# A change to a kernel

A Trainium2 kernel in Tile. Each change is traced through the code before it is run; then its result is given, and at the end why.

## The inputs

From the reference program:

~~~python
D_MODEL = 1024
BATCH = 1
SEQ = 512
DEPTH = 2
D_MIX = D_MODEL
N_MIXERS = 4
G_WIDTH = D_MIX // N_MIXERS
HEAD_DIM = 64
N_GROUP_HEADS = G_WIDTH // HEAD_DIM
D_FF = 2816
RMS_EPS = 1e-6
POOL_WINDOWS = (2, 4, 8, 16)
POOL_CH = G_WIDTH // len(POOL_WINDOWS)
RWKV_HEADS = N_GROUP_HEADS
RWKV_N = HEAD_DIM
RWKV_W_RANK = 64
RWKV_A_RANK = 32
RWKV_G_RANK = 64
RWKV_SIZES = (G_WIDTH, G_WIDTH, G_WIDTH, RWKV_W_RANK, RWKV_A_RANK, RWKV_G_RANK)
RWKV_COLS = sum(RWKV_SIZES)
RWKV_LN_EPS = 64e-5
NSA_HEADS = N_GROUP_HEADS
NSA_CMP_LEN = 32
NSA_CMP_STRIDE = 16
NSA_CMP_HIDDEN = 128
NSA_SEL_BLOCK = 64
NSA_TOP_N = 16
NSA_WINDOW = 512
NSA_QBLK = 64
NSA_FORCE_BONUS = 1e4
NSA_NEG = -1e9
NSA_SIZES = (G_WIDTH,) + (HEAD_DIM,) * 6 + (3 * NSA_HEADS,)
NSA_COLS = sum(NSA_SIZES)
CONV_WIDTH = 3
CONV_COLS = 3 * G_WIDTH
P_SIZES = (G_WIDTH, RWKV_COLS, NSA_COLS, CONV_COLS)
P_TOTAL = sum(P_SIZES)
kernel_name = "hybrid_parallel_heads_block"
~~~

The reference program's inputs, by name, type and shape:

~~~text
x: float32 [1, 512, 1024]
ffn1_norm: float32 [2, 1024]
ffn1_w_gate: float32 [2, 1024, 2816]
ffn1_w_up: float32 [2, 1024, 2816]
ffn1_w_down: float32 [2, 2816, 1024]
mix_norm: float32 [2, 1024]
w_in: float32 [2, 1024, 2604]
pool_w: float32 [2, 4, 64, 64]
pool_scale: float32 [2, 256]
rwkv_mu: float32 [2, 928]
rwkv_w0: float32 [2, 256]
rwkv_w_up: float32 [2, 64, 256]
rwkv_a0: float32 [2, 256]
rwkv_a_up: float32 [2, 32, 256]
rwkv_g_up: float32 [2, 64, 256]
rwkv_k_k: float32 [2, 256]
rwkv_k_a: float32 [2, 256]
rwkv_r_k: float32 [2, 4, 64]
rwkv_ln_w: float32 [2, 256]
rwkv_ln_b: float32 [2, 256]
nsa_q_norm: float32 [2, 64]
nsa_k_norm: float32 [2, 3, 64]
nsa_cmp_pos: float32 [2, 32, 64]
nsa_cmp_k_w1: float32 [2, 2048, 128]
nsa_cmp_k_w2: float32 [2, 128, 64]
nsa_cmp_v_w1: float32 [2, 2048, 128]
nsa_cmp_v_w2: float32 [2, 128, 64]
conv_w: float32 [2, 3, 256]
w_out: float32 [2, 1024, 1024]
ffn2_norm: float32 [2, 1024]
ffn2_w_gate: float32 [2, 1024, 2816]
ffn2_w_up: float32 [2, 1024, 2816]
ffn2_w_down: float32 [2, 2816, 1024]
~~~

## The kernel

This version passes the check below. Parts that the changes do not touch are left out, as marked.

~~~python
import math
from contextlib import ExitStack
import numpy as np
import concourse.bass as bass
import concourse.tile as tile
from concourse import mybir
from concourse._compat import with_exitstack
F32 = mybir.dt.float32
F32R = mybir.dt.float32r
I32 = mybir.dt.int32
AF = mybir.ActivationFunctionType
ALU = mybir.AluOpType
AX = mybir.AxisListType
PSUM = bass.MemoryType.PSUM
P = 128
DEPTH = 2
D = 1024
S = 512
FF = 2816
NF = FF // P
NFH = NF // 2
NCH = D // P
HD = 64
C = 64
NC = S // C
NEG = -1e9
RMS_EPS = 1e-6
LN_EPS = 64e-5
DECAY = math.exp(-0.5)
GELU_A = 0.044715
GELU_B = math.sqrt(2.0 / math.pi)
SHIFTED = ["L0", "L1", "k0", "r0", "v0", "k1", "r1", "v1"]
NAMES = "L0 L1 k0 r0 v0 KV k1 r1 v1 KS q0 q1 VS a0 a1 c0 u0 b0 c1 u1 b1".split()
NT = len(NAMES)
def _layout(entries):
    off, pos = {}, 0
    for name, width in entries:
        off[name] = (pos, width)
        pos += width
    return off, pos
CST, NCST = _layout([
# ... lines 42 to 44 left out
VEC, NVEC = _layout([
# ... lines 46 to 48 left out
MAT, NMAT = _layout([("wg", 256), ("aup", 256), ("pw", 256), ("w2k", 128), ("w2v", 64)])
def _constants():
    c = np.zeros((P, NCST), np.float32)
    def put(name, a):
        o, w = CST[name]
        c[:, o:o + w] = np.asarray(a, np.float32).reshape(P, w)
# ... lines 55 to 81 left out
    put("sl", np.broadcast_to(np.tile(slopes, 4)[None], (P, 16)))
    return c
class Net:
    PRI = (0, 0, 300, 2000, 3000)
    def __init__(self, ctx, tc):
        self.ctx, self.tc, self.nc = ctx, tc, tc.nc
        pool = lambda name, bufs, **kw: ctx.enter_context(tc.tile_pool(name=name, bufs=bufs, **kw))
        self.cst = pool("cst", 1)
        self.vp = pool("vp", 2)
        self.hp = pool("hp", 1)
# ... lines 92 to 95 left out
        self.ps = pool("ps", 1, space=PSUM)
        self.dr = pool("dr", 1, space=bass.MemoryType.DRAM)
        self.n = 0
    def nm(self, s):
        self.n += 1
        return f"{s}_{self.n}"
    def psum(self, tag, bufs):
        return self.ps.tile([P, 512], F32, tag=tag, name=self.nm(tag), bufs=bufs)
    def pd(self):
        return self.psum("d", 2)
    def pr(self):
        return self.psum("r", 2)
    def pn(self):
        return self.psum("n", 2)
    def tmp(self):
        return self.tp.tile([P, 520], F32, tag="t", name=self.nm("t"))
    def small(self, n, tag, dt=F32, bufs=2):
        return self.sm.tile([P, n], dt, tag=tag, name=self.nm(tag), bufs=bufs)
    def constants(self, cst):
        t = self.cst.tile([P, NCST], F32, tag="cst", name="cst")
        self.nc.sync.dma_start(t, cst)
        self.c = {k: t[:, o:o + w] for k, (o, w) in CST.items()}
        self.ident = self.c["ident"]
    def zeros(self):
        zero = self.tmp()
        self.nc.gpsimd.memset(zero, 0.0)
        self.adram = self.dr.tile([P, 1040], F32, tag="a", name="adram")
        self.tdram = self.dr.tile([2, P, 1040], F32, tag="t", name="tdram")
        for k in range(2):
            for q in range(2):
                self.nc.sync.dma_start(self.tdram[k, 64 * q:64 * q + 64].rearrange("b (s w) -> (b s) w", w=520), zero)
    def vectors(self, vec):
        nc = self.nc
        v = self.vp.tile([P, NVEC], F32, tag="vec", name=self.nm("vec"))
        nc.sync.dma_start(v, vec)
        self.v = {k: v[:, o:o + w] for k, (o, w) in VEC.items()}
    def derive(self, mat):
        nc = self.nc
        m = self.vp.tile([P, NMAT], F32, tag="mat", name=self.nm("mat"), bufs=1)
        nc.sync.dma_start(m, mat)
        d = self.vp.tile([P, 24], F32, tag="der", name=self.nm("der"))
        self.m = {k: m[:, o:o + w] for k, (o, w) in MAT.items()}
        self.om = d[:, 0:8]
        nc.vector.tensor_scalar(self.om, self.v["mu"], -1.0, 1.0, ALU.mult, ALU.add)
# ... lines 140 to 158 left out
        for _ in range(3):
# ... lines 160 to 162 left out
    def wload(self, src, n):
        w = self.wst.tile([P, 2048], F32, tag="w", name=self.nm("w"))
        self.nc.sync.dma_start(w[:, :n], src)
        return w
    def split(self, w, n):
        hi = self.wsp.tile([P, 1024], F32R, tag="wh", name=self.nm("wh"))
        lo = self.wsp.tile([P, 1024], F32R, tag="wl", name=self.nm("wl"))
        self.cut(hi[:, :n], lo[:, :n], w)
        return hi, lo
    def cut(self, hi, lo, w):
        self.nc.scalar.copy(hi, w)
        self.nc.vector.tensor_sub(lo, w, hi.bitcast(F32))
    def mm3(self, ps, wh, wl, xh, xl, n, first=True, last=True, order=None):
        for i, k in enumerate(order or range(n)):
            sl = slice(k * P, (k + 1) * P)
            self.nc.tensor.matmul(ps, wh[:, sl], xh[:, k], start=(first and i == 0), stop=False)
            self.nc.tensor.matmul(ps, wh[:, sl], xl[:, k], start=False, stop=False)
            self.nc.tensor.matmul(ps, wl[:, sl], xh[:, k], start=False, stop=(last and i == n - 1))
    def feed(self, c, g, h, square=True):
        nc = self.nc
        x = self.x[:, c]
        nc.scalar.activation(h[0][:, c], x, AF.Copy, scale=g[:, c:c + 1])
        nc.vector.scalar_tensor_tensor(h[1][:, c], x, g[:, c:c + 1], h[0][:, c].bitcast(F32), ALU.mult, ALU.subtract)
        if square:
            self.square(c)
    def square(self, c):
        nc = self.nc
        x = self.x[:, c]
        if c == 0:
            nc.scalar.activation(self.sq, x, AF.Square)
            return
        t = self.tmp()[:, :S]
        nc.scalar.activation(t, x, AF.Square)
        (nc.vector if c % 2 else nc.gpsimd).tensor_add(self.sq, self.sq, t)
    def htiles(self, pool):
        return [pool.tile([P, NCH, S], F32R, tag=t, name=self.nm(t)) for t in ("hh", "hl")]
    def stats(self):
        nc = self.nc
        st = self.psum("c", 1)
        for i in range(4):
            nc.tensor.matmul(st[:, i:i + 1], self.sq[:, i * P:(i + 1) * P], self.c["ones"], start=True, stop=True)
        v = self.small(4, "nv")
        nc.vector.tensor_scalar(v, st[:, 0:4], 1.0 / D, RMS_EPS, ALU.mult, ALU.add)
        y = self.small(4, "ny")
        self.rsqrt(v, y, [P, 4])
        self.inv = y
    def spread(self):
        nc = self.nc
        y = self.inv
        bc = self.psum("o", 1)
        for i in range(4):
            nc.tensor.transpose(bc[:, i * P:(i + 1) * P], y[:, i:i + 1].to_broadcast([P, P]), self.ident)
        self.rs = self.vp.tile([P, S], F32, tag="rs", name=self.nm("rs"), bufs=1)
        nc.scalar.copy(self.rs, bc)
    def gateup(self, wgu, ff):
        if self.pre:
            ws, self.pre = self.pre, None
            return ws
        w = self.wload(wgu[:, ff], 2048)
        return [self.split(w[:, o:o + 1024], 1024) for o in (0, 1024)]
    def act(self, ah, al, pg, pu):
        nc = self.nc
        t = self.tmp()[:, :S]
        nc.vector.tensor_mul(t, pg, self.rs)
        th = self.tmp()[:, :S]
        nc.scalar.activation(th, t, AF.Tanh, scale=0.5)
        nc.vector.scalar_tensor_tensor(th, th, 1.0, t, ALU.add, ALU.mult)
        nc.vector.tensor_mul(th, th, pu)
        nc.scalar.copy(ah, th)
        nc.gpsimd.tensor_sub(al, th, ah.bitcast(F32))
    def ffn(self, h, wgu, wd, g, spill):
        nc = self.nc
        nh = None
        with self.tc.tile_pool(name=self.nm("ap"), bufs=1) as ap:
            for half in range(2):
                ah = ap.tile([P, NFH, S], F32R, tag="ah", name=self.nm("ah"))
                al = ap.tile([P, NFH, S], F32R, tag="al", name=self.nm("al"))
# ... lines 240 to 279 left out
    def mix(self, h, win, wout, cmpk, cmpv, g):
# ... lines 281 to 283 left out
        def tilep(i):
# ... lines 285 to 297 left out
            else:
# ... lines 299 to 302 left out
                self.mp = self.mes.enter_context(self.tc.tile_pool(name=self.nm("mp"), bufs=1))
# ... lines 304 to 309 left out
        hp = self.hes.enter_context(self.tc.tile_pool(name=self.nm("h2"), bufs=1))
# ... lines 311 to 323 left out
    def open_x(self):
        self.xes = ExitStack()
        xp = self.xes.enter_context(self.tc.tile_pool(name=self.nm("xp"), bufs=1))
        self.sq = xp.tile([P, S], F32, tag="sq", name=self.nm("sq"))
        xp.tile([P, 72], F32, tag="gap", name=self.nm("gap"))
        self.x = xp.tile([P, NCH, S], F32, tag="x", name=self.nm("x"))
    def mt(self, name, shape, dt=F32, bufs=None):
        kw = {} if bufs is None else {"bufs": bufs}
        return self.mp.tile(shape, dt, tag=name, name=self.nm(name), **kw)
    def homes(self):
        self.L0 = self.mt("L0", [P, S])
        self.uring()
        for n in ("cblk0", "cblk1", "q0", "q1"):
            self.mt(n, [P, S])
        self.mt("T32", [P, 256], bufs=2)
    def yt(self, c):
        t = self.mt({0: "cblk0", 1: "cblk1", 6: "q0", 7: "q1"}[c], [P, S])
        self.y[c] = t
        return t
    def mixers(self, tilep, cmpk, cmpv):
# ... lines 344 to 348 left out
        PR = self.PRI
        raw = {}
        st = {}
        def at(off, fn, *a):
            save = self.tc.cur_priority
            self.tc.cur_priority = p0 + off
            r = fn(*a)
            self.tc.cur_priority = save
            return r
        def take(i, ps):
            n = NAMES[i]
            if n in SHIFTED:
                sh[n] = self.shift(ps, i)
            else:
                t = self.ring() if n in ("VS", "KV") else self.mt(n, [P, S])
                nc.vector.tensor_mul(t, ps, self.rs)
                raw[n] = t
            if "L0" in sh and "L1" in sh and "rw" not in st:
                st["rw"] = Rwkv(self, sh)
            for j in range(2):
                if all(n in sh for n in ("L0", "L1", f"k{j}", f"r{j}", f"v{j}")) and j not in st:
                    st[j] = 1
                    st["rw"].prep(j)
            if n == "KV":
                st["cmp"] = self.compress(self.cmp_blocks(raw[n]), cmpk, cmpv)
            if all(n in raw for n in ("KV", "q0", "q1", "KS", "VS")) and "L1" in sh and "u" not in st:
                st["u"] = at(PR[1], self.nsa, raw, sh["L1"], st["cmp"]) if PR[1] else self.nsa(raw, sh["L1"], st["cmp"])
        first = [tilep(i) for i in range(2)]
        for i in range(2):
            take(i, first[i])
        for i in range(2, 13):
            take(i, tilep(i))
        rw = st["rw"]
        units = st["u"]
        at(PR[0], rw.solve)
        late = self.conv(1, tilep, 18)
        def filler():
            for j in range(2):
                self.pool(j, tilep(13 + j))
            for piece in self.conv(0, tilep, 15):
                piece()
        at(PR[4], filler)
        def chain(g):
            for _ in rw.chain(g):
                pass
            rw.out(g)
        for k, _ in enumerate(units):
            if k in (1, 3, 5):
                at(PR[4] + 10 * k, late[k // 2])
            if k == 5:
                self.yh = self.hp.tile([P, NCH, S], F32R, tag="hh", name=self.nm("yh"))
                self.yl = self.hp.tile([P, NCH, S], F32R, tag="hl", name=self.nm("yl"))
        at(PR[2], chain, 0)
        at(PR[2] + 200, chain, 1)
        for c in (0, 1, 6, 7, 4, 5):
            at(PR[4] + 100, self.put, c, slice(0, S), self.y[c])
        self.tc.cur_priority = p0 + 10000
    def put(self, c, sl, src):
        self.nc.scalar.copy(self.yh[:, c, sl], src)
        self.nc.vector.tensor_sub(self.yl[:, c, sl], src, self.yh[:, c, sl].bitcast(F32))
    def ring(self):
        return self.mt("s", [P, S], bufs=7)
    def rring(self):
        return self.mt("s", [P, S], F32R, bufs=7)
    def uring(self):
        return self.mt("u", [P, 16 + S], bufs=3)
    def shift(self, ps, i):
        nc = self.nc
        name = NAMES[i]
        mi = SHIFTED.index(name)
        p = self.tmp()[:, :S]
        nc.vector.tensor_mul(p, ps, self.rs)
        m = self.tmp()
        nc.gpsimd.memset(m[:, 0:1], 0.0)
        nc.scalar.activation(m[:, 1:S + 1], p, AF.Copy, scale=self.v["mu"][:, mi:mi + 1])
        if name[0] == "L":
            t = self.L0 if name == "L0" else self.mt(name, [P, S])
        else:
            if name[0] == "v":
                vt = self.mt(name, [P, C + S])
                t = vt[:, C:]
                if name == "v0":
                    self.v0 = vt
                    nc.gpsimd.memset(vt[:, 0:C], 0.0)
            else:
                t = self.mt("kr", [P, S], bufs=4)
        nc.vector.scalar_tensor_tensor(t, p, self.om[:, mi:mi + 1], m[:, 0:S], ALU.mult, ALU.add)
        return t
    def headnorm(self, sqs, eps, psum, tmp):
        nc = self.nc
        rows = 2 * len(sqs)
        pst = psum()
        for k, sq in enumerate(sqs):
            for i in range(4):
                o = rows * i + 2 * k
                nc.tensor.matmul(pst[:, o:o + 2], sq[:, i * P:(i + 1) * P], self.c["bd"][:, 0:P:HD],
                                 start=True, stop=True)
        v = self.small(4 * rows, f"hv{rows}")
        y = self.small(4 * rows, f"hy{rows}")
        if eps is None:
            nc.vector.tensor_scalar(v, pst[:, 0:4 * rows], 1e-24, None, ALU.max)
        else:
            nc.vector.tensor_scalar(v, pst[:, 0:4 * rows], 1.0 / HD, eps, ALU.mult, ALU.add)
        self.rsqrt(v, y, [P, 4 * rows])
        y3 = y.rearrange("p (i r) -> p i r", r=rows)
        for k in range(len(sqs)):
            w = tmp()[:, :S]
            nc.scalar.copy(w.rearrange("p (i a b) -> p i a b", i=4, b=HD),
                           y3[:, :, 2 * k:2 * k + 2].unsqueeze(3).to_broadcast([P, 4, 2, HD]))
            b = psum()
            for i in range(4):
                nc.tensor.transpose(b[:, i * P:(i + 1) * P], w[:, i * P:(i + 1) * P], self.ident)
            yield b
    def nsa(self, raw, L1, cmp):
        nc = self.nc
        v, c = self.v, self.c
        Q = [raw["q0"], raw["q1"]]
        KS, VS = raw["KS"], raw["VS"]
        VT = self.mt("VT", [P, 2, 4, P], F32R)
        pv = self.pn()
        for i in range(4):
            nc.tensor.transpose(pv[:, i * P:(i + 1) * P], VS[:, i * P:(i + 1) * P], self.ident)
        for br in range(2):
            src = pv.rearrange("p (i d) -> p i d", i=4)[:, :, 64 * br:64 * br + 64]
# ... lines 473 to 483 left out
        for br, hs in enumerate(halves):
# ... lines 485 to 495 left out
        pg = self.pn()
# ... lines 497 to 506 left out
        def at(fn, *a):
            nonlocal p1
            save, self.tc.cur_priority = self.tc.cur_priority, p1
            r = fn(*a)
            p1, self.tc.cur_priority = self.tc.cur_priority, save
            return r
# ... lines 513 to 568 left out
        def run():
            yt = self.mt("T16", [P, 2, S])
            self.y[4], self.y[5] = yt[:, 0], yt[:, 1]
            prev = None
            for u in units:
                sc = at(scores, *u)
                if prev is not None:
                    at(values, *prev)
                prev = (sc, *u)
                yield
            at(values, *prev)
# ... lines 580 to 630 left out
        pk = self.pn()
# ... lines 632 to 657 left out
    def compressed(self, Q, kbd, vc, gh):
# ... lines 659 to 666 left out
        E = self.mt("KS", [P, S]).rearrange("p (i h n) -> p i h n", i=4, h=4)
        ef = E.rearrange("p i h n -> p (i h n)")
        e3 = E.rearrange("p i h n -> p (i h) n")
        bc = lambda a: a.unsqueeze(2).to_broadcast([P, 16, 32])
# ... lines 671 to 685 left out
    def conv(self, j, tilep, i):
# ... lines 687 to 689 left out
        def gate():
            pc = tilep(i)
            st["c"] = self.uring()[:, :S]
            nc.vector.tensor_mul(st["c"], pc, self.rs)
            nc.gpsimd.tensor_mul(st["c"], st["c"], self.rs)
        def taps():
            pu = tilep(i + 1)
            z = self.uring()[:, :S + 2]
            nc.gpsimd.memset(z[:, 0:2], 0.0)
            nc.vector.tensor_mul(z[:, 2:], st["c"], pu)
            t = self.yt(6 + j)
            nc.scalar.activation(t, z[:, 0:S], AF.Copy, scale=cw[:, j:j + 1])
            for w in (1, 2):
                nc.vector.scalar_tensor_tensor(t, z[:, w:w + S], cw[:, 2 * w + j:2 * w + j + 1], t, ALU.mult, ALU.add)
            nc.gpsimd.tensor_mul(t, t, self.rs)
        def close():
            pb = tilep(i + 2)
            nc.vector.tensor_mul(self.y[6 + j], self.y[6 + j], pb)
        return [gate, taps, close]
    def pool(self, j, pa):
        nc = self.nc
        u = self.uring()
        nc.gpsimd.memset(u[:, 0:16], 0.0)
        nc.vector.tensor_mul(u[:, 16:], pa, self.rs)
        a = self.uring()
        b = self.uring()
        add = nc.gpsimd.tensor_add
        add(a[:, 1:], u[:, 1:], u[:, :-1])
        nc.gpsimd.memset(a[:, 0:1], 0.0)
        if j == 1:
            nc.gpsimd.memset(b[:, 0:2], 0.0)
            add(b[:, 2:], a[:, 2:], a[:, :-2])
            nc.gpsimd.memset(a[:, 0:4], 0.0)
            add(a[:, 4:], b[:, 4:], b[:, :-4])
        sh = 2 if j == 0 else 8
        nc.gpsimd.tensor_copy(b[0:64, 16:], a[0:64, 16:])
        add(b[64:, 16:], a[64:, 16:], a[64:, 16 - sh:S + 16 - sh])
        tot = b[:, 16:]
        fix = self.c["pfix"][:, j * 16:(j + 1) * 16]
        nc.vector.tensor_mul(a[:, 0:16], tot[:, 0:16], fix)
        nc.vector.scalar_tensor_tensor(tot, tot, self.c["pinv"][:, j:j + 1], u[:, 16:], ALU.mult, ALU.subtract)
        nc.vector.tensor_sub(tot[:, 0:16], a[:, 0:16], u[:, 16:32])
        pp = self.pn()
        nc.tensor.matmul(pp, self.m["pw"][:, j * P:(j + 1) * P], tot, start=True, stop=True)
        nc.scalar.activation(self.yt(j), pp, AF.Copy, scale=self.v["ps"][:, j:j + 1])
class Rwkv:
    def __init__(self, net, sh):
        self.net, self.sh = net, sh
        nc = net.nc
        self.T0 = sh["L0"]
        nc.scalar.activation(self.T0, self.T0, AF.Tanh, scale=net.c["sc"])
        nc.vector.tensor_scalar(self.T0[64:], self.T0[64:], 0.5, 0.5, ALU.mult, ALU.add)
        self.sav = net.mt("sav", [P, NC, 2, 2, HD])
        self.KR, self.AK, self.W, self.bv = [], [], [], []
        self.Hb = []
        for i in range(5):
            h = net.mt(f"H{i}", [P, 2, P])
            nc.gpsimd.memset(h, 0.0)
            self.Hb.append(h)
    def prep(self, j):
        net = self.net
        nc, v, c, sh, sav = net.nc, net.v, net.c, self.sh, self.sav
        js = slice(j * P, (j + 1) * P)
        k, r, vv = sh[f"k{j}"], sh[f"r{j}"], sh[f"v{j}"]
        psw = net.pr()
        nc.tensor.matmul(psw, net.m["wg"][0:64, js], self.T0[0:64], start=True, stop=True)
        lw = net.tmp()[:, :S]
        nc.scalar.activation(lw, psw, AF.Tanh, bias=net.hw0[:, j:j + 1], scale=0.5)
        nc.vector.tensor_scalar(lw, lw, -0.5 * DECAY, -0.5 * DECAY, ALU.mult, ALU.add)
        psa = net.pr()
        nc.tensor.matmul(psa, net.m["aup"][0:32, js], sh["L1"][0:32], start=True, stop=True)
        tha = net.tmp()[:, :S]
        nc.scalar.activation(tha, psa, AF.Tanh, bias=net.ha0[:, j:j + 1], scale=0.5)
        cs = net.tmp()[:, :S]
        nc.vector.tensor_tensor_scan(cs, c["rmask"], lw, 0.0, ALU.mult, ALU.add)
        E = net.tmp()[:, :NC * (C + 1)].rearrange("p (a b) -> p a b", b=C + 1)
        nc.gpsimd.memset(E[:, :, 0:1], 1.0)
        nc.scalar.activation(E[:, :, 1:], cs.rearrange("p (a b) -> p a b", b=C), AF.Exp)
        Em = net.tmp()[:, :S].rearrange("p (a b) -> p a b", b=C)
        nc.scalar.activation(Em, cs.rearrange("p (a b) -> p a b", b=C), AF.Exp, scale=-1.0)
        w = net.mt(f"W{j}", [P, NC])
        nc.gpsimd.tensor_copy(w, E[:, :, C])
        self.W.append(w)
        sq = net.tmp()[:, :S]
        nc.scalar.activation(sq, k, AF.Square, scale=v["kk"][:, j:j + 1])
        rb = next(net.headnorm([sq], None, net.pr, net.tmp))
        kk = net.tmp()[:, :S]
        nc.vector.scalar_tensor_tensor(kk, k, v["kk"][:, j:j + 1], rb, ALU.mult, ALU.mult)
        kr = net.mt(f"KR{j}", [P, NC, 2, C])
        r3 = lambda a: a.rearrange("p (a b) -> p a b", b=C)
        nc.vector.tensor_mul(kr[:, :, 0], r3(kk), E[:, :, 0:C])
        nc.vector.tensor_mul(kr[:, :, 1], r3(r), E[:, :, 1:])
        ak = net.mt(f"AK{j}", [P, NC, 2, C])
        nc.vector.scalar_tensor_tensor(kk, tha, 1.0, kk, ALU.add, ALU.mult)
        nc.vector.scalar_tensor_tensor(ak[:, :, j], r3(kk), -0.5, Em, ALU.mult, ALU.mult)
        nc.vector.tensor_scalar(tha, tha, net.hka[:, j:j + 1], net.oka[:, j:j + 1], ALU.mult, ALU.add)
        nc.vector.tensor_mul(tha, tha, k)
        nc.vector.tensor_mul(ak[:, :, 1 - j], r3(tha), Em)
        nc.vector.scalar_tensor_tensor(tha, tha, v["rk"][:, j:j + 1], r, ALU.mult, ALU.mult)
        for g in range(2):
            pv = net.pr()
            for cc in range(4):
                ch = 4 * g + cc
                if j == 0:
                    nc.tensor.transpose(pv[:, cc * P:(cc + 1) * P], net.v0[:, ch * C:(ch + 2) * C], net.ident)
                else:
                    nc.tensor.transpose(pv[0:64, cc * P:(cc + 1) * P], vv[:, ch * C:(ch + 1) * C], net.ident)
            hs = slice(64 * (1 - j), 64 * (2 - j))
            nc.scalar.copy(sav[hs, 4 * g:4 * g + 4, j].rearrange("p a b d -> p a (b d)"),
                           pv[hs].rearrange("p (a b) -> p a b", b=P))
        pb = net.pr()
        nc.tensor.matmul(pb, c["bd"], tha, start=True, stop=True)
        nc.vector.tensor_mul(vv, vv, pb)
        self.bv.append(vv)
        self.KR.append(kr)
        self.AK.append(ak)
    def chain(self, g):
        net = self.net
        nc, sav, KR, W = net.nc, self.sav, self.KR, self.W
        M, T64 = self.M, self.T64
        for cc in range(4):
            ch = 4 * g + cc
            H = self.Hb[ch % 5]
            pr = net.psum("c", 1)
            for j in range(2):
                a, b = slice(64 * j, 64 * j + 64), slice(64 * (1 - j), 64 * (2 - j))
                if ch > 0:
                    nc.tensor.matmul(pr[a, 0:P], KR[j][:, ch, 0], H[:, j], start=True, stop=False)
                for hp in range(2):
                    o = pr[a, hp * 64:hp * 64 + 64]
                    nc.tensor.matmul(o, M[b, j, hp, ch, 0], sav[b, ch, j, hp], start=(ch == 0),
                                     stop=(ch == 0 or hp == 1))
            R = net.mt("R", [P, P], bufs=2)
            nc.scalar.copy(R, pr[:, :P])
            pa = net.psum("c", 1)
            for j in range(2):
                a = slice(64 * j, 64 * j + 64)
                for hp in range(2):
                    hs = slice(64 * hp, 64 * hp + 64)
                    nc.tensor.matmul(pa[a, hs], T64[a, hp, ch], R[a, hs], start=True, stop=True)
            nc.scalar.copy(sav[0:64, ch, 0].rearrange("p b d -> p (b d)"), pa[0:64, :P])
            nc.vector.tensor_copy(sav[64:, ch, 1].rearrange("p b d -> p (b d)"), pa[64:, :P])
            if ch == NC - 1:
                yield
                return
            phs = net.psum("c", 1)
            for j in range(2):
                for hp in range(2):
                    hs = slice(64 * hp, 64 * hp + 64)
                    nc.tensor.matmul(phs[hs, j * 64:j * 64 + 64],
                                     self.AK[j][:, ch].rearrange("p a b -> p (a b)")[:, hs], sav[:, ch, j, hp],
                                     start=True, stop=True)
            Hn = self.Hb[(ch + 1) % 5]
            for hp in range(2):
                hs = slice(64 * hp, 64 * hp + 64)
                p3 = phs[hs, 0:P].rearrange("p (j v) -> p j v", v=HD)
                if ch == 0:
                    nc.vector.tensor_copy(Hn[hs, :, hs], p3)
                else:
                    for j in range(2):
                        nc.vector.scalar_tensor_tensor(Hn[hs, j, hs], H[hs, j, hs], W[j][hs, ch:ch + 1],
                                                       p3[:, j], ALU.mult, ALU.add)
            yield
    def out(self, g):
        net = self.net
        nc, v, sav, KR = net.nc, net.v, self.sav, self.KR
        M = self.M
        py = []
        for j in range(2):
            p = net.pr()[:, 0:256]
            p4 = p.rearrange("p (c h v) -> p c h v", c=2, h=2)
            for cc in range(4):
                ch = 4 * g + cc
                H = self.Hb[ch % 5]
                par = slice(64 * (ch % 2), 64 * (ch % 2) + 64)
                if ch > 0:
                    nc.tensor.matmul(p4[par, cc // 2].rearrange("p h v -> p (h v)"), KR[j][:, ch, 1], H[:, j],
                                     start=True, stop=False)
                for hp in range(2):
                    nc.tensor.matmul(p4[par, cc // 2, hp], M[:, j, hp, ch, 1], sav[:, ch, j, hp], start=(ch == 0),
                                     stop=(ch == 0 or hp == 1))
            py.append(p)
        y = self.ln(py)
        pt = net.pr()
        for j in range(2):
            for cc in range(2):
                i = 2 * j + cc
                nc.tensor.transpose(pt[:, i * P:(i + 1) * P], y[:, j, cc].rearrange("p h v -> p (h v)"), net.ident)
        ts_ = slice(256 * g, 256 * g + 256)
        t = net.tmp()[:, :S]
        for j in range(2):
            tj = t[:, 256 * j:256 * j + 256]
            nc.scalar.activation(tj, pt[:, 256 * j:256 * j + 256], AF.Identity, bias=v["lnb"][:, j:j + 1],
                                 scale=v["lnw"][:, j:j + 1])
            nc.vector.tensor_add(tj, tj, self.bv[j][:, ts_])
        pg = net.pr()
        for j in range(2):
            nc.tensor.matmul(pg[:, 256 * j:256 * j + 256], net.m["wg"][64:, j * P:(j + 1) * P], self.T0[64:, ts_],
                             start=True, stop=True)
        nc.vector.tensor_mul(t, t, pg)
        for j in range(2):
            net.put(2 + j, ts_, t[:, 256 * j:256 * j + 256])
    def ln(self, py):
        net = self.net
        nc = net.nc
        bc = lambda a: a.unsqueeze(2).to_broadcast([P, 4, HD])
        y = net.tmp()[:, :S].rearrange("p (j c h v) -> p j c h v", j=2, c=2, h=2)
        yf = y.rearrange("p j c h v -> p j (c h) v")
        mu = net.small(8, "lmu")
        for j in range(2):
            nc.vector.tensor_reduce(mu[:, 4 * j:4 * j + 4], py[j].rearrange("p (a v) -> p a v", v=HD), AX.X, ALU.add)
        nc.vector.tensor_scalar(mu, mu, 1.0 / HD, None, ALU.mult)
        for j in range(2):
            nc.vector.tensor_sub(yf[:, j], py[j].rearrange("p (a v) -> p a v", v=HD), bc(mu[:, 4 * j:4 * j + 4]))
        t = net.tmp()[:, :S]
        nc.scalar.activation(t, y.rearrange("p j c h v -> p (j c h v)"), AF.Square)
        var = net.small(8, "lvar")
        nc.vector.tensor_reduce(var, t.rearrange("p (a v) -> p a v", v=HD), AX.X, ALU.add)
        nc.vector.tensor_scalar(var, var, 1.0 / HD, LN_EPS, ALU.mult, ALU.add)
        rs = net.small(8, "lrs")
        net.rsqrt(var, rs, [P, 8])
        ya = y.rearrange("p j c h v -> p (j c h) v")
        nc.vector.tensor_mul(ya, ya, rs.unsqueeze(2).to_broadcast([P, 8, HD]))
        return y
    def solve(self):
        net = self.net
        nc, c, KR, AK, W = net.nc, net.c, self.KR, self.AK, self.W
        dma = nc.sync.dma_start
        M = net.mt("M", [P, 2, 2, NC, 2, C])
        for j in range(2):
            for hp in range(2):
                hs = slice(64 * hp, 64 * hp + 64)
                for g in range(2):
                    pm = net.pr()
                    for i in range(4):
                        ch = 4 * g + i
                        nc.tensor.matmul(pm[:, i * P:(i + 1) * P], AK[j][hs, ch].rearrange("p a b -> p (a b)"),
                                         KR[j][hs, ch].rearrange("p a b -> p (a b)"), start=True, stop=True)
                    nc.vector.tensor_mul(M[:, j, hp, 4 * g:4 * g + 4].rearrange("p c a b -> p c (a b)"),
                                         pm.rearrange("p (i a) -> p i a", i=4),
                                         c["msk"].unsqueeze(1).to_broadcast([P, 4, P]))
        ad, td = net.adram, net.tdram
        av = ad.rearrange("(j b s) w -> j b (s w)", j=2, s=4)[:, :, 0:C * C].rearrange("j b (s t) -> j s b t", t=C)
        for j in range(2):
            dma(av[j], M[64 * j:64 * j + 64, j, :, :, 0].rearrange("s h c t -> s (h c) t"))
        blk = net.mt("T32", [P, 256], bufs=2).rearrange("p (a b) -> p a b", b=16)
        dma(blk, ad[:, 0:1024].rearrange("b (i t) -> b i t", t=C)[:, :, 0:16])
        Tb = net.tmp()[:, :S].rearrange("p (k a b) -> p k a b", k=2, a=16)
        tmp = net.tmp()
        eng = nc.vector
        nc.gpsimd.memset(Tb, 0.0)
        nc.gpsimd.memset(Tb[:, 0].rearrange("p a b -> p (a b)")[:, 0:256:17], 1.0)
        T = Tb[:, 0]
        for s in range(15):
            n = 15 - s
            m = tmp[:, :n * (s + 1)].rearrange("p (a b) -> p a b", b=s + 1)
            eng.tensor_mul(m, blk[:, s, s + 1:16].unsqueeze(2).to_broadcast([P, n, s + 1]),
                           T[:, s, 0:s + 1].unsqueeze(1).to_broadcast([P, n, s + 1]))
            eng.tensor_add(T[:, s + 1:, 0:s + 1], T[:, s + 1:, 0:s + 1], m)
        eng.tensor_copy(Tb[:, 1], T.rearrange("p a b -> p b a"))
        T16 = net.mt("T16", [P, 2, NC, C])
        TT = net.mt("TT", [P, 2, NC, C])
        for k in range(2):
# ... lines 953 to 955 left out
        for k in range(2):
            for j in range(2):
                dma((T16, TT)[k][64 * j:64 * j + 64].rearrange("s h c t -> s (h c) t"), tv[k, j])
        f = lambda t: t.rearrange("p c t -> p (c t)")
        pair = lambda t, n: t.rearrange("p (c t) -> p c t", t=n)
        insts = [(j, cc) for cc in range(NC) for j in range(2)]
        top = lambda j: slice(64 * j, 64 * j + 32)
        bot = lambda j: slice(64 * j + 32, 64 * j + 64)
        NO, U, pt, p2, T32 = {}, {}, {}, {}, {}
        for hp in range(2):
            NO[hp] = pair(net.tmp()[:, :S], C)
            for j in range(2):
                a = slice(64 * j, 64 * j + 64)
                nc.gpsimd.tensor_mul(NO[hp][a], M[a, j, hp, :, 0], c["off1"][a].unsqueeze(1).to_broadcast([64, NC, C]))
            pu = net.pr()
            for j, cc in insts:
                a = slice(64 * j, 64 * j + 64)
                nc.tensor.matmul(pu[a, cc * C:cc * C + C], NO[hp][a, cc], T16[a, hp, cc], start=True, stop=True)
            U[hp] = pair(net.tmp()[:, :S], C)
            nc.scalar.copy(f(U[hp]), pu)
        for hp in range(2):
            p2 = net.pr()
            for j, cc in insts:
                o = cc * 32
                nc.tensor.matmul(p2[top(j), o:o + 32], TT[top(j), hp, cc, 0:32], U[hp][top(j), cc, 0:32], start=True, stop=True)
            T32[hp] = net.mt("T32", [P, 256], bufs=2).rearrange("p (c t) -> p c t", t=32)
            for j in range(2):
                nc.vector.tensor_add(T32[hp][top(j)], pair(p2[top(j), 0:256], 32), T16[top(j), hp, :, 0:32])
            pt = net.pr()
            for j, cc in insts:
                a = slice(64 * j, 64 * j + 64)
                nc.tensor.matmul(pt[a, cc * C:cc * C + C], U[hp][a, cc], TT[a, hp, cc], start=True, stop=True)
            nc.vector.tensor_add(f(TT[:, hp]), f(TT[:, hp]), pt)
        for hp in range(2):
            p3 = net.pr()
            for j, cc in insts:
                o = cc * 32
                nc.tensor.matmul(p3[bot(j), o:o + 32], M[top(j), j, hp, cc, 0, 32:64], T32[hp][top(j), cc],
                                 start=True, stop=True)
            for j in range(2):
                nc.scalar.copy(f(T32[hp][bot(j)]), p3[bot(j), 0:256])
        for hp in range(2):
            p4 = net.pr()
            for j, cc in insts:
                o = cc * 32
                nc.tensor.matmul(p4[top(j), o:o + 32], T32[hp][bot(j), cc], TT[bot(j), hp, cc, 32:64],
                                 start=True, stop=True)
            for j in range(2):
                nc.vector.tensor_copy(TT[top(j), hp, :, 32:64], pair(p4[top(j), 0:256], 32))
        for g in range(2):
            for j in range(2):
                ake = net.tmp()[:, :S].rearrange("p (a b) -> p a b", b=P)
                akv = AK[j][:, 4 * g:4 * g + 4].rearrange("p c a b -> p c (a b)")
                nc.vector.tensor_mul(ake, akv, W[j][:, 4 * g:4 * g + 4].unsqueeze(2).to_broadcast([P, 4, P]))
                pk = net.pr()
                for cc in range(4):
                    nc.tensor.transpose(pk[:, cc * P:(cc + 1) * P], ake[:, cc], net.ident)
                nc.scalar.copy(akv, pk.rearrange("p (c a) -> p c a", c=4))
        self.M, self.T64 = M, TT
@with_exitstack
def tile_hybrid_trunk(ctx, tc, x, cst, vec, mat, win, wout, g1, d1, g2, d2, cmpk, cmpv, out):
    nc = tc.nc
    net = Net(ctx, tc)
    net.open_x()
    net.xd = net.dr.tile([P, NCH, S], F32, tag="xd", name="xd")
    net.out = out
    net.vectors(vec[0])
    w = net.wst.tile([P, 2048], F32, tag="w", name="w_first")
    nc.sync.dma_start(w[:, :1024], g1[0][:, 0, :1024])
    for c in range(NCH):
        nc.sync.dma_start(net.x[:, c], x[c * P:(c + 1) * P])
    nc.sync.dma_start(w[:, 1024:], g1[0][:, 0, 1024:])
    net.constants(cst)
    h = net.htiles(net.hp)
    net.pre = [net.split(w[:, :1024], 1024)]
    for c in range(NCH):
        net.feed(c, net.v["g1"], h, False)
    net.pre.append(net.split(w[:, 1024:], 1024))
    for c in range(NCH):
        net.square(c)
    def late():
        net.derive(mat[0])
        net.zeros()
    net.late = late
    for l in range(DEPTH):
        h = net.ffn(h, g1[l], d1[l], net.v["gm"], True)
        h = net.mix(h, win[l], wout[l], cmpk[l], cmpv[l], net.v["g2"])
        if l + 1 < DEPTH:
            net.vectors(vec[l + 1])
            net.derive(mat[l + 1])
            h = net.ffn(h, g2[l], d2[l], net.v["g1"], False)
            net.hes.close()
        else:
            net.ffn(h, g2[l], d2[l], None, False)
    net.hes.close()
    net.xes.close()
def _arrange(i):
    L = DEPTH
    f = lambda n: np.asarray(i[n])
    def chan(a):
        return a.reshape(L, -1, P).transpose(0, 2, 1)
    W = f("w_in")
    A, B = 0, 256
    N = B + 928
    V = N + 652
# ... lines 1061 to 1071 left out
    for n in NAMES:
        for e in cols[n]:
            parts.append(W[:, :, e[0]:e[0] + e[1]] if isinstance(e, tuple) else e)
    win = np.concatenate(parts, 2).reshape(L, NCH, P, NT, P).transpose(0, 2, 3, 1, 4).reshape(L, P, NT, D)
    wout = f("w_out").reshape(L, NCH, P, NCH, P).transpose(0, 2, 3, 1, 4).reshape(L, P, NCH, D)
    def gu(n):
        a = np.stack([f(f"{n}_w_gate"), f(f"{n}_w_up")], 1)
        return a.reshape(L, 2, NCH, P, NF, P).transpose(0, 3, 4, 1, 2, 5).reshape(L, P, NF, 2 * D)
    def dn(n):
        a = f(f"{n}_w_down").reshape(L, 2, NFH, P, NCH, P)
        return a.transpose(0, 3, 1, 4, 2, 5).reshape(L, P, 2, NCH, NFH * P)
    mu = f("rwkv_mu")
# ... lines 1084 to 1087 left out
    vecs = [chan(f("ffn1_norm")), chan(f("mix_norm")), chan(f("ffn2_norm")), chan(mus), chan(f("rwkv_w0")),
            chan(f("rwkv_a0")), chan(f("rwkv_k_k")), chan(f("rwkv_k_a")), chan(f("rwkv_r_k").reshape(L, 256)),
            chan(f("rwkv_ln_w")), chan(f("rwkv_ln_b")), chan(np.tile(f("nsa_q_norm"), (1, 2))),
            chan(np.concatenate([kn[:, 1], kn[:, 2]], 1)), chan(np.tile(kn[:, 0], (1, 2))),
# ... lines 1092 to 1094 left out
    def put(name, a, r0=0, c0=0):
        o = MAT[name][0] + c0
        mat[:, r0:r0 + a.shape[1], o:o + a.shape[2]] = a
# ... lines 1098 to 1103 left out
    put("w2k", np.tile(f("nsa_cmp_k_w2"), (1, 1, 2)))
# ... lines 1105 to 1111 left out
def kernel(**inputs):
# ... lines 1113 to 1116 left out
    for name, a in _arrange(inputs).items():
        a = np.ascontiguousarray(a)
        arrays[f"in_{name}"] = a
        args.append(nc.dram_tensor(f"in_{name}", a.shape, mybir.dt.from_np(a.dtype), kind="ExternalInput").ap())
    out = nc.dram_tensor("out", (D, S), F32, kind="ExternalOutput").ap()
# ... lines 1122 to 1126 left out
~~~

## The check

Each version is built for the chip and then run in the instruction-level simulator with its race detector on. The run must end, and the outputs must be finite and agree with the reference within bounds. A version can fail by a data race, a semaphore race, a deadlock, NaN or inf, wrong values, a read of memory that it has not written, or a refusal by the build. The simulator fills memory that was never written with NaN and refuses most reads of bytes that still belong to an earlier tile. Tile gives a tile its slot at its first write; tiles of one tag take their slots in the order in which the code first writes them, while other ready work may be reordered; a deadlock over slots is found when the kernel is built.

## Change 1, to the kernel above

~~~diff
--- before.py
+++ after.py
@@ -389,8 +389,7 @@
                 piece()
         at(PR[4], filler)
         def chain(g):
-            for _ in rw.chain(g):
-                pass
+            rw.chain(g)
             rw.out(g)
         for k, _ in enumerate(units):
             if k in (1, 3, 5):
@@ -407,9 +406,9 @@
         self.nc.scalar.copy(self.yh[:, c, sl], src)
         self.nc.vector.tensor_sub(self.yl[:, c, sl], src, self.yh[:, c, sl].bitcast(F32))
     def ring(self):
-        return self.mt("s", [P, S], bufs=7)
+        return self.mt("s", [P, S], bufs=6)
     def rring(self):
-        return self.mt("s", [P, S], F32R, bufs=7)
+        return self.mt("s", [P, S], F32R, bufs=6)
     def uring(self):
         return self.mt("u", [P, 16 + S], bufs=3)
     def shift(self, ps, i):
@@ -741,11 +740,7 @@
         nc.vector.tensor_scalar(self.T0[64:], self.T0[64:], 0.5, 0.5, ALU.mult, ALU.add)
         self.sav = net.mt("sav", [P, NC, 2, 2, HD])
         self.KR, self.AK, self.W, self.bv = [], [], [], []
-        self.Hb = []
-        for i in range(5):
-            h = net.mt(f"H{i}", [P, 2, P])
-            nc.gpsimd.memset(h, 0.0)
-            self.Hb.append(h)
+        self.H = net.mt("H", [P, NC, 2, HD])
     def prep(self, j):
         net = self.net
         nc, v, c, sh, sav = net.nc, net.v, net.c, self.sh, self.sav
@@ -803,53 +798,88 @@
         self.bv.append(vv)
         self.KR.append(kr)
         self.AK.append(ak)
+    def early(self, M):
+        net = self.net
+        nc, sav, KR, AK, W = net.nc, self.sav, self.KR, self.AK, self.W
+        self.KT = net.mt("KT", [P, NC, 2, HD])
+        for g in range(2):
+            pk, pm = net.pr(), net.pr()
+            for j in range(2):
+                a, b = slice(64 * j, 64 * j + 64), slice(64 * (1 - j), 64 * (2 - j))
+                for cc in range(4):
+                    ch = 4 * g + cc
+                    nc.tensor.matmul(pk[a, cc * P:(cc + 1) * P], KR[j][:, ch, 0], net.ident, start=True, stop=True)
+                    for hp in range(2):
+                        o = cc * P + hp * HD
+                        nc.tensor.matmul(pm[a, o:o + HD], M[b, j, hp, ch, 0], sav[b, ch, j, hp], start=True, stop=True)
+            nc.scalar.copy(self.KT[:, 4 * g:4 * g + 4].rearrange("p c h k -> p (c h k)"), pk)
+            self.take(g, pm)
+        for g in range(2):
+            for j in range(2):
+                ake = net.tmp()[:, :S].rearrange("p (a b) -> p a b", b=P)
+                akv = AK[j][:, 4 * g:4 * g + 4].rearrange("p c a b -> p c (a b)")
+                nc.vector.tensor_mul(ake, akv, W[j][:, 4 * g:4 * g + 4].unsqueeze(2).to_broadcast([P, 4, P]))
+                pk = net.pr()
+                for cc in range(4):
+                    nc.tensor.transpose(pk[:, cc * P:(cc + 1) * P], ake[:, cc], net.ident)
+                nc.scalar.copy(akv, pk.rearrange("p (c a) -> p c a", c=4))
+    def take(self, g, ps):
+        nc, sav = self.net.nc, self.sav
+        for j, copy in enumerate((nc.scalar.copy, nc.vector.tensor_copy)):
+            a = slice(64 * j, 64 * j + 64)
+            copy(sav[a, 4 * g:4 * g + 4, j].rearrange("p c h v -> p c (h v)"), ps[a].rearrange("p (c x) -> p c x", c=4))
+    def carry(self):
+        net = self.net
+        nc, sav, KR, AK, M, T64 = net.nc, self.sav, self.KR, self.AK, self.M, self.T64
+        each = lambda g: [(j, cc, hp, 4 * g + cc, slice(64 * j, 64 * j + 64)) for cc in range(4) for j in range(2)
+                          for hp in range(2)]
+        for g in range(2):
+            pg, pu = net.pr(), net.pr()
+            for j, cc, hp, ch, a in each(g):
+                o = cc * P + hp * HD
+                nc.tensor.matmul(pg[a, o:o + HD], T64[a, hp, ch], self.KT[a, ch, hp], start=True, stop=True)
+            for j, cc, hp, ch, a in each(g):
+                o = cc * P + hp * HD
+                nc.tensor.matmul(pu[a, o:o + HD], T64[a, hp, ch], sav[a, ch, j, hp], start=True, stop=True)
+            for j, copy in enumerate((nc.scalar.copy, nc.vector.tensor_copy)):
+                a = slice(64 * j, 64 * j + 64)
+                copy(M[a, j, :, 4 * g:4 * g + 4, 0], pg[a].rearrange("p (c h k) -> p h c k", c=4, h=2))
+            self.take(g, pu)
+        for g in range(2):
+            pp = [net.pr(), net.pr()]
+            for j, cc, hp, ch, a in each(g):
+                hs, o = slice(64 * hp, 64 * hp + 64), cc * HD
+                nc.tensor.matmul(pp[j][hs, o:o + HD], M[a, j, hp, ch, 0],
+                                 AK[j][a, ch].rearrange("p a b -> p (a b)")[:, hs], start=True, stop=True)
+            for j, cc, hp, ch, a in each(g):
+                hs, o = slice(64 * hp, 64 * hp + 64), 256 + cc * HD
+                nc.tensor.matmul(pp[j][hs, o:o + HD], M[a, j, hp, ch, 0], M[a, j, hp, ch, 1], start=True, stop=True)
+            for j in range(2):
+                part = lambda o: pp[j][:, o:o + 256].rearrange("p (c k) -> p c k", c=4)
+                cs = slice(4 * g, 4 * g + 4)
+                nc.scalar.copy(KR[j][:, cs, 0], part(0))
+                nc.vector.tensor_add(KR[j][:, cs, 1], KR[j][:, cs, 1], part(256))
     def chain(self, g):
         net = self.net
-        nc, sav, KR, W = net.nc, self.sav, self.KR, self.W
-        M, T64 = self.M, self.T64
-        for cc in range(4):
-            ch = 4 * g + cc
-            H = self.Hb[ch % 5]
-            pr = net.psum("c", 1)
+        nc, sav, KR, AK, W, H = net.nc, self.sav, self.KR, self.AK, self.W, self.H
+        for ch in range(4 * g, min(4 * g + 4, NC - 1)):
+            p = net.psum("c", 1)
             for j in range(2):
-                a, b = slice(64 * j, 64 * j + 64), slice(64 * (1 - j), 64 * (2 - j))
-                if ch > 0:
-                    nc.tensor.matmul(pr[a, 0:P], KR[j][:, ch, 0], H[:, j], start=True, stop=False)
-                for hp in range(2):
-                    o = pr[a, hp * 64:hp * 64 + 64]
-                    nc.tensor.matmul(o, M[b, j, hp, ch, 0], sav[b, ch, j, hp], start=(ch == 0),
-                                     stop=(ch == 0 or hp == 1))
-            R = net.mt("R", [P, P], bufs=2)
-            nc.scalar.copy(R, pr[:, :P])
-            pa = net.psum("c", 1)
-            for j in range(2):
-                a = slice(64 * j, 64 * j + 64)
+                o = slice(j * HD, j * HD + HD)
                 for hp in range(2):
                     hs = slice(64 * hp, 64 * hp + 64)
-                    nc.tensor.matmul(pa[a, hs], T64[a, hp, ch], R[a, hs], start=True, stop=True)
-            nc.scalar.copy(sav[0:64, ch, 0].rearrange("p b d -> p (b d)"), pa[0:64, :P])
-            nc.vector.tensor_copy(sav[64:, ch, 1].rearrange("p b d -> p (b d)"), pa[64:, :P])
-            if ch == NC - 1:
-                yield
-                return
-            phs = net.psum("c", 1)
-            for j in range(2):
-                for hp in range(2):
-                    hs = slice(64 * hp, 64 * hp + 64)
-                    nc.tensor.matmul(phs[hs, j * 64:j * 64 + 64],
-                                     self.AK[j][:, ch].rearrange("p a b -> p (a b)")[:, hs], sav[:, ch, j, hp],
-                                     start=True, stop=True)
-            Hn = self.Hb[(ch + 1) % 5]
-            for hp in range(2):
-                hs = slice(64 * hp, 64 * hp + 64)
-                p3 = phs[hs, 0:P].rearrange("p (j v) -> p j v", v=HD)
-                if ch == 0:
-                    nc.vector.tensor_copy(Hn[hs, :, hs], p3)
-                else:
-                    for j in range(2):
-                        nc.vector.scalar_tensor_tensor(Hn[hs, j, hs], H[hs, j, hs], W[j][hs, ch:ch + 1],
-                                                       p3[:, j], ALU.mult, ALU.add)
-            yield
+                    nc.tensor.matmul(p[hs, o], AK[j][:, ch].rearrange("p a b -> p (a b)")[:, hs], sav[:, ch, j, hp],
+                                     start=True, stop=(ch == 0))
+                if ch > 0:
+                    for hp in range(2):
+                        hs = slice(64 * hp, 64 * hp + 64)
+                        nc.tensor.matmul(p[hs, o], KR[j][hs, ch, 0], H[hs, ch, j], start=False, stop=True)
+            if ch == 0:
+                nc.vector.tensor_copy(H[:, 1].rearrange("p j v -> p (j v)"), p[:, 0:P])
+            else:
+                for j in range(2):
+                    nc.vector.scalar_tensor_tensor(H[:, ch + 1, j], H[:, ch, j], W[j][:, ch:ch + 1],
+                                                   p[:, j * HD:j * HD + HD], ALU.mult, ALU.add)
     def out(self, g):
         net = self.net
         nc, v, sav, KR = net.nc, net.v, self.sav, self.KR
@@ -860,14 +890,12 @@
             p4 = p.rearrange("p (c h v) -> p c h v", c=2, h=2)
             for cc in range(4):
                 ch = 4 * g + cc
-                H = self.Hb[ch % 5]
                 par = slice(64 * (ch % 2), 64 * (ch % 2) + 64)
-                if ch > 0:
-                    nc.tensor.matmul(p4[par, cc // 2].rearrange("p h v -> p (h v)"), KR[j][:, ch, 1], H[:, j],
-                                     start=True, stop=False)
                 for hp in range(2):
-                    nc.tensor.matmul(p4[par, cc // 2, hp], M[:, j, hp, ch, 1], sav[:, ch, j, hp], start=(ch == 0),
-                                     stop=(ch == 0 or hp == 1))
+                    hs, o = slice(64 * hp, 64 * hp + 64), p4[par, cc // 2, hp]
+                    nc.tensor.matmul(o, M[:, j, hp, ch, 1], sav[:, ch, j, hp], start=True, stop=(ch == 0))
+                    if ch > 0:
+                        nc.tensor.matmul(o, KR[j][hs, ch, 1], self.H[hs, ch, j], start=False, stop=True)
             py.append(p)
         y = self.ln(py)
         pt = net.pr()
@@ -934,6 +962,7 @@
             dma(av[j], M[64 * j:64 * j + 64, j, :, :, 0].rearrange("s h c t -> s (h c) t"))
         blk = net.mt("T32", [P, 256], bufs=2).rearrange("p (a b) -> p a b", b=16)
         dma(blk, ad[:, 0:1024].rearrange("b (i t) -> b i t", t=C)[:, :, 0:16])
+        self.early(M)
         Tb = net.tmp()[:, :S].rearrange("p (k a b) -> p k a b", k=2, a=16)
         tmp = net.tmp()
         eng = nc.vector
@@ -1002,16 +1031,8 @@
                                  start=True, stop=True)
             for j in range(2):
                 nc.vector.tensor_copy(TT[top(j), hp, :, 32:64], pair(p4[top(j), 0:256], 32))
-        for g in range(2):
-            for j in range(2):
-                ake = net.tmp()[:, :S].rearrange("p (a b) -> p a b", b=P)
-                akv = AK[j][:, 4 * g:4 * g + 4].rearrange("p c a b -> p c (a b)")
-                nc.vector.tensor_mul(ake, akv, W[j][:, 4 * g:4 * g + 4].unsqueeze(2).to_broadcast([P, 4, P]))
-                pk = net.pr()
-                for cc in range(4):
-                    nc.tensor.transpose(pk[:, cc * P:(cc + 1) * P], ake[:, cc], net.ident)
-                nc.scalar.copy(akv, pk.rearrange("p (c a) -> p c a", c=4))
         self.M, self.T64 = M, TT
+        self.carry()
 @with_exitstack
 def tile_hybrid_trunk(ctx, tc, x, cst, vec, mat, win, wout, g1, d1, g2, d2, cmpk, cmpv, out):
     nc = tc.nc
~~~

### Trace

1. The hunks, in order.
- `mixers.chain`: `rw.chain(g)` becomes a plain call.
- `ring`, `rring`: tag `s`, `[P, S]`, 7 slots to 6.
- `Rwkv.__init__`: tags `H0`..`H4` and their memsets go; `H` `[P, 8, 2, 64]` comes.
- `early`: new tag `KT`; PSUM tag `r`; writes `sav[a]` through `take`; holds the moved `AK` transposes (tag `t`).
- `carry`: PSUM `pg`, `pu`, `pp[0..1]` (tag `r`); rewrites `M[a, j, :, :, 0]`, `sav[a]`, `KR[j][:, :, 0]`, `KR[j][:, :, 1]`.
- `chain`: one tile of tag `c` per chunk; tag `R` goes; no `yield`.
- `out`: a K=128 matmul, then a K=64 matmul on `self.H[hs, ch, j]`.
- `solve`: calls `early(M)` after the `blk` load and `carry()` at the end; the old `AK` block goes.

2. Does `chain` still emit instructions? The new body has no `yield`, so the call runs it directly.

3. Space in pool `mp`, bytes per partition. Removed: 5 × 1024 (`H0`..`H4`), 2 × 512 (`R`), 2048 (one `s` slot), in all 8192. Added: `H` 8·2·64·4 = 4096 and `KT` 4096, in all 8192. The net change is 0. PSUM gains no tag.

4. Six slots of `s`: the printed users are `VS` and `KV` in `take`. The users in `nsa`, `scores`, `values` and `compress` are left out, so the live count cannot be formed.

5. The algebra. For tile j, `a` holds the rows written from `ak[:, :, j]` and `b` the key rows; `prep` writes `sav[hs]` with `hs` equal to `b`. The old code computes R = κᵀH + M[b,0]ᵀv, u = T64ᵀR, H' = W·H + AKᵀ[u; v], y = rᵀH + M[:,1]ᵀ[u; v], with κ = `KR[j][:, ch, 0]`.
- `early`: `matmul(pk[a, ...], KR[j][:, ch, 0], net.ident)` has lhsT [128, 64] and rhs [128, 128], giving κᵀ as [64 times, (h k)], the layout of `KT`. `pm` gives M[b,0]ᵀv.
- `carry`: `pg` is G = T64ᵀκᵀ, `pu` is u0 = T64ᵀM[b,0]ᵀv, so u = u0 + G·H.
- `pp[j][hs, 0:256]` is Gᵀ·AK[a][:, hs], indexed [k, k']. As lhsT in `chain` it contributes AK[a]ᵀ·G·H, the missing part of H'.
- `pp[j][hs, 256:512]` is Gᵀ·M[a,1], indexed [k, t]. Added to r, it contributes M[a,1]ᵀ·G·H, the missing part of y.
Both recurrences equal the old ones term for term.

6. Who writes before each read?
- `sav[a]`: `take(g, pm)` writes it, `pu` reads it, `take(g, pu)` overwrites it.
- `H`: g=0 runs ch 0..3 and writes `H[:, 1]`..`H[:, 4]`; g=1 runs `range(4, 7)` and writes `H[:, 5]`..`H[:, 7]`. `out(0)` reads indices 1..3, `out(1)` reads 4..7. `H[:, 0]` is guarded by `if ch > 0` in both functions. All 128 partitions are written, so the dropped memsets, which zeroed off-diagonal blocks, leave no hole.
- PSUM cover: `pm`, `pg`, `pu` use `o = cc * P + hp * HD`, from 0 to 448, width 64, for both `a`. `pk` uses 0, 128, 256, 384, width 128. `pp[j]` uses 0..192 and 256..448 for both `hs`. Every copied element has a writer.

7. Overwrites in place. `M[a, j, hp, ch, 0]` is read by `dma(av[j], ...)`, by `NO[hp]` and by `p3`, all traced before `carry`. `early` reads `M[b, j, ...]`, which `carry` leaves alone. `AK` is transposed in `early`, after the matmuls that form `M` have read the untransposed form; `carry` needs the transposed, `W`-scaled form and gets it. `KR[j][:, cs, 0]` is replaced after `pk` and the `M` matmuls. Each pair is a write after a read on one tile, which Tile tracks, DMA included.

8. Slots of tag `r`, two buffers. `pk` and `pm` take both; the g=1 pair needs only the `KT` copy and `take`, which need only g=0 matmuls. `pg`/`pu` and `pp[0]`/`pp[1]` repeat this; the `pp` matmuls read `M` copied out of `pg` tiles that are released by that copy. Never are three tiles needed at once. `ake` is released by its four transposes. In `chain`, tile ch+1 of tag `c` follows the VectorE reads of tile ch.

9. Written-bits. The Trainium skill, "PSUM — Partial Sum Buffer", states that a start matmul clears the bits of the whole bank on the quadrants it writes, and that matmuls complete in program order.
- `chain`, ch=1, j=0: start on partitions 0:64, start on 64:128, then both accumulations onto columns 0:64. The second start touches other quadrants than the first. The j=1 starts come after j=0 has finished accumulating and clear bits only. ch=0 has no accumulation; ch=6 repeats ch=1.
- `out`, ch=1, `par` = 64:128: start on columns 0:64, accumulate, start on 64:128, accumulate. ch=3 uses columns 128:256 likewise. No start falls inside an open group, given that Tile keeps same-bank matmuls in traced order.

10. Row tiles and banks. The same page warns that two row tiles of one tiling mode writing one bank × quadrant at once collide.
- `pm`: rows 64:128 write partitions 0:64, rows 0:64 write 64:128; quadrants differ.
- `pg`, `pu`, `chain`: rows `a` or `hs` write the same-numbered partitions, one K=64 row tile per quadrant.
- `pp[j]`: rows `a` follow j, and each j owns a bank.
- `out`: do rows 0:64 (hp=0) and rows 64:128 (hp=1) meet? Both write partitions `par` of one bank. The sequence is K=128, rows 0:64, K=128, rows 64:128. The Trainium skill, "TensorE: Matmul & The Clock Gate", ties concurrent matmuls to distinct row groups and has them start and end in order. `matmul(o, M[:, j, hp, ch, 1], sav[:, ch, j, hp], start=True, ...)` stands between the two and occupies all four row groups on the same columns, so each neighbouring pair shares rows. The two half tiles are never adjacent. Whether such a matmul is a formal fence, the Trainium skill does not say; this closure is by inference.

11. Operand legality. PSUM is read only by ScalarE and VectorE. `tensor_add(KR..., KR..., part(256))` and the `scalar_tensor_tensor` each take one PSUM input; `H` and `W[j][:, ch:ch + 1]` both start at partition 0. The copy into `M[a, j, :, 4g:4g+4, 0]` has three free dimensions, h=2, c=4, k=64, matching `"p (c h k) -> p h c k"`. lhsT and rhs share their start partition, 0 or 64, in every new matmul. ScalarE and VectorE reads of one bank are serialized by Tile.

12. Weighing. No fault certain on every schedule was found: values, cover, written-bits, `r` slots and space all close on printed lines. Two possibilities remain: a bank conflict reported between the half-row matmuls in `out`, and a slot deadlock from six `s` buffers, decided in lines left out. The riskiest new access is `matmul(o, KR[j][hs, ch, 1], self.H[hs, ch, j], start=False, stop=True)`, closed by the K=128 start matmul issued before each one. The version is expected to pass.

Verdict before the run: it passes the check (chance of passing: 60 in 100).

### Result

The version failed with a data race.

~~~text
PsumBankConflict: PSUM bank conflict (core 0): PE WRITE(r_881_4997) and the earlier PE WRITE(r_881_4997) both use PSUM bank 3, partitions 64-95, and nothing orders them: the earlier instruction is PE instruction #2535 and engine PE is only synchronized with PE instructions through #2531. PSUM collision: two Tensor Engine matmuls from different row tiles (stationary operands at SBUF partitions 0 and 64, tiling mode 64x64) write the same PSUM bank quadrant (partitions 64-127 and 64-127) without ordering. The PE array runs different row tiles of one tiling mode concurrently; on trn2 this is NRT error 1004 (PSUM_COLLISION) at 4 or more fp32 columns per matmul and silently wrong sums at 1-2 columns.
Prior Instruction I-5001 :  PE Matmult out=[dt.float32@r_881_4997_set+32768:[[512, 64], [1, 64]]] in=[dt.float32@H_378_2609_set+128:[[1024, 64], [1, 64]], dt.float32@KR0_417_2775_set+192:[[1024, 64], [1, 64]]] start_tensor_calc=False stop_tensor_calc=True tile_size=(64, 64) tile_position=(0, 64) 
Current Instruction I-5003 :  PE Matmult out=[dt.float32@r_881_4997_set+32832:[[512, 64], [1, 64]]] in=[dt.float32@H_378_2609_set+65664:[[1024, 64], [1, 64]], dt.float32@KR0_417_2775_set+65728:[[1024, 64], [1, 64]]] start_tensor_calc=False stop_tensor_calc=True tile_size=(64, 64) tile_position=(64, 64) 
  Fi
~~~

## Trying a fix

Both writers named by the message are the `KR` matmuls of `out` for `ch` = 1, `j` = 0. I-5001 has `hp` = 0 (`H` offset 128, row tile 0, output column 0); I-5003 has `hp` = 1 (`H` offset 65664, row tile 64, output column 64). Partition offset 32768 is 64 rows of 512, so both write partitions 64-127 of one bank. PE is synchronized only through #2531, before #2535. Step 10 wrongly took the K=128 matmul between them as a fence. The change brought this in by splitting K=128 `H` into `self.H[hs, ch, j]`. The message is cut at "Fi". A repair must give each row tile its own bank. Indexing the two `py` tiles by `hp` does so without restoring block-diagonal `H`; `ln` must follow. `chain` separates its row tiles by partition, `pp` by bank.

~~~diff
--- before.py
+++ after.py
@@ -885,17 +885,15 @@
         nc, v, sav, KR = net.nc, net.v, self.sav, self.KR
         M = self.M
-        py = []
+        py = [net.pr()[:, 0:256] for _ in range(2)]
+        p4 = [p.rearrange("p (j c v) -> p j c v", j=2, c=2) for p in py]
         for j in range(2):
-            p = net.pr()[:, 0:256]
-            p4 = p.rearrange("p (c h v) -> p c h v", c=2, h=2)
             for cc in range(4):
                 ch = 4 * g + cc
                 par = slice(64 * (ch % 2), 64 * (ch % 2) + 64)
                 for hp in range(2):
-                    hs, o = slice(64 * hp, 64 * hp + 64), p4[par, cc // 2, hp]
+                    hs, o = slice(64 * hp, 64 * hp + 64), p4[hp][par, j, cc // 2]
                     nc.tensor.matmul(o, M[:, j, hp, ch, 1], sav[:, ch, j, hp], start=True, stop=(ch == 0))
                     if ch > 0:
                         nc.tensor.matmul(o, KR[j][hs, ch, 1], self.H[hs, ch, j], start=False, stop=True)
-            py.append(p)
         y = self.ln(py)
         pt = net.pr()
@@ -923,11 +921,11 @@
         bc = lambda a: a.unsqueeze(2).to_broadcast([P, 4, HD])
         y = net.tmp()[:, :S].rearrange("p (j c h v) -> p j c h v", j=2, c=2, h=2)
-        yf = y.rearrange("p j c h v -> p j (c h) v")
+        yf = y.rearrange("p j c h v -> p (j c) h v")
         mu = net.small(8, "lmu")
-        for j in range(2):
-            nc.vector.tensor_reduce(mu[:, 4 * j:4 * j + 4], py[j].rearrange("p (a v) -> p a v", v=HD), AX.X, ALU.add)
+        for h in range(2):
+            nc.vector.tensor_reduce(mu[:, 4 * h:4 * h + 4], py[h].rearrange("p (a v) -> p a v", v=HD), AX.X, ALU.add)
         nc.vector.tensor_scalar(mu, mu, 1.0 / HD, None, ALU.mult)
-        for j in range(2):
-            nc.vector.tensor_sub(yf[:, j], py[j].rearrange("p (a v) -> p a v", v=HD), bc(mu[:, 4 * j:4 * j + 4]))
+        for h in range(2):
+            nc.vector.tensor_sub(yf[:, :, h], py[h].rearrange("p (a v) -> p a v", v=HD), bc(mu[:, 4 * h:4 * h + 4]))
         t = net.tmp()[:, :S]
         nc.scalar.activation(t, y.rearrange("p j c h v -> p (j c h v)"), AF.Square)
~~~

Rows 0:64 now write only `py[0]` and rows 64:128 only `py[1]`, two live tiles in two banks. The count on tag `r` stays two and each uses 256 columns. Every accumulation still follows its own start, so the written-bits hold. `ln` subtracts per head and leaves `y` in the old order, so later readers are unchanged. The remaining risk is a later race or wrong values that the first fault hid. Chance of passing: 85 in 100.

The patched version passed the check.

The pass confirms that one bank per row tile removes the conflict; the patched version was not run on a chip. The sentence "A repair must give each row tile its own bank" is too strong: a real synchronization between the two row tiles, outputs in different quadrants, or a return to K=128 would also keep the rule. The patch cures the fault without an added wait and keeps the split `H`. It gives up an overlap: both `py` tiles now stay open until the `j` = 1 matmuls, whereas the reduction of `py[0]` could start after those of `j` = 0. No further printed place needs mending. The `ln` hunks were not tested alone.

## Why change 1 failed

The Trainium skill, "PSUM — Partial Sum Buffer", gives the rule: different row tiles may not access one PSUM bank at the same time, and software has to synchronize them. Before the change, every matmul into tile `p` of `out` had K=128, so no two row tiles shared its bank. On a chip such an overlap is error 1004 at this width; whether the failing version would meet it was not run.

The trace in hindsight. Step 10 put the right question, "do rows 0:64 (hp=0) and rows 64:128 (hp=1) meet?", but closed it with "The two half tiles are never adjacent" and "this closure is by inference". In-order start and end still allows overlap, and the PSUM page it cites puts the synchronization on software. An unproved fence should have counted as an open conflict.

Step 12 named this very access as the riskiest, called it "closed by the K=128 start matmul", and ranked a pass above it.

The space sum of step 3 and the cover of step 6 recount correctly. The second doubt, six slots of `s`, did not bite: the patched version keeps `bufs=6` and passes.

To carry over. When a change brings in matmuls on different row tiles, as here K=64 matmuls whose operands start at partitions 0 and 64, list the bank and output partitions of each. Two row tiles of one tiling mode on one bank and quadrant are a conflict unless a synchronization orders them, and a full-height matmul issued between them is not to be counted as ordering.
